# A change to a kernel

A Trainium2 kernel in raw Bass. Each change is traced through the code before it is run; then its result is given, and at the end why.

## The inputs

From the reference program:

~~~python
D_MODEL = 1024
BATCH = 1
SEQ = 256
DEPTH = 1
DEC_BATCH = 8
DEC_SEQ = 4
PAST_LEN = 2048
PAGE_SIZE = 128
D_PLE = 256
EPS = 1e-6
CONV_W = 4
W_LRU = D_MODEL
LRU_BLOCKS = 8
LRU_BW = W_LRU // LRU_BLOCKS
LRU_C = 8.0
D_INNER = 2 * D_MODEL
SSD_HEADDIM = 64
SSD_HEADS = D_INNER // SSD_HEADDIM
SSD_GROUPS = 8
SSD_HPG = SSD_HEADS // SSD_GROUPS
SSD_STATE = 128
SSD_GN = SSD_GROUPS * SSD_STATE
SSD_CONV_DIM = D_INNER + 2 * SSD_GN
SSD_CHUNK = 128
IN_COLS = 2 * W_LRU + D_INNER + SSD_CONV_DIM + SSD_HEADS + 2 * D_MODEL
N_EGROUPS = 4
EXP_PER_GROUP = 4
N_EXPERTS = N_EGROUPS * EXP_PER_GROUP
TOP_K = 2
D_FF_E = 512
kernel_name = 'hybrid_rglru_ssd_hmoe_step'
~~~

The reference program's inputs, by name, type and shape:

~~~text
x_prompt: float32 [1, 256, 1024]
x_sample: float32 [8, 4, 1024]
state_lru_h: float32 [1, 8, 1024]
state_lru_conv: float32 [1, 8, 3, 1024]
state_ssd: float32 [1, 8, 32, 64, 128]
state_ssd_conv: float32 [1, 8, 3, 4096]
p_prompt: float32 [1, 1, 256, 256]
p_sample: float32 [1, 8, 4, 256]
g_mix: float32 [1, 1024]
w_in: float32 [1, 1024, 10272]
lru_conv_w: float32 [1, 4, 1024]
lru_conv_b: float32 [1, 1024]
lru_wa: float32 [1, 8, 128, 128]
lru_ba: float32 [1, 1024]
lru_wx: float32 [1, 8, 128, 128]
lru_bx: float32 [1, 1024]
lru_lambda: float32 [1, 1024]
ssd_conv_w: float32 [1, 4, 4096]
ssd_conv_b: float32 [1, 4096]
ssd_dt_bias: float32 [1, 32]
ssd_A_log: float32 [1, 32]
ssd_D: float32 [1, 32]
ssd_norm_g: float32 [1, 2048]
w_br_lru: float32 [1, 1024, 1024]
w_br_ssd: float32 [1, 2048, 1024]
w_out: float32 [1, 1024, 1024]
g_ffn: float32 [1, 1024]
w_router_g: float32 [1, 1024, 4]
b_router_g: float32 [1, 4]
w_router_e: float32 [1, 1024, 16]
b_router_e: float32 [1, 16]
w1: float32 [1, 16, 1024, 512]
w3: float32 [1, 16, 1024, 512]
w2: float32 [1, 16, 512, 1024]
w_ple_proj: float32 [1, 256, 1024]
g_ple: float32 [1, 1024]
g_ple_gate: float32 [1, 1024]
w_ple_gate: float32 [1, 1024, 1024]
g_final: float32 [1024]
~~~

## The kernel

This version passes the check below. Parts that the changes do not touch are left out, as marked.

~~~python
from contextlib import ExitStack
import numpy as np
import concourse.bass as bass
from concourse import mybir
F32 = mybir.dt.float32
F32R = mybir.dt.float32r
I32 = mybir.dt.int32
ALU = mybir.AluOpType
ACT = mybir.ActivationFunctionType
AX = mybir.AxisListType
ds = bass.ds
P = 128
D = 1024
KC = D // P
NP = 256
NB, NT = 8, 4
NS = NB * NT
T = NP + NS
QC = 2
TOK = [(0, P), (P, P), (NP, NS)]
G = 8
H = 32
PAD = 3 + NP + NB * (3 + NT)
SMP = 3 + NP
CVW = PAD - 3
EPS = 1e-6
NE, NEG, EPG, FF = 16, 4, 4, 512
FC = FF // P
S = 64
XSTEPS = (2 * T - 1) // S
CPE = -(-T // S)
TB = 96
TK = [(0, TB), (TB, TB), (2 * TB, TB)]
BT = 4
SB = BT * S
LS = 2 * BT
NPR = 6
RING = 2 * NPR
O_LRU, O_LGATE, O_Z, O_XS = 0, 1024, 2048, 4096
O_B, O_C, O_DT, O_GA, O_GB = 6144, 7168, 8192, 8224, 9248
IN_COLS = 10272
C_SW, C_SB, C_LW, C_NG, C_GMIX, C_GFFN, C_GPLE, C_GPG, C_GFIN, C_LB, C_BA, C_BX, C_LAM, C_END = (
    0, 128, 160, 192, 208, 216, 224, 232, 240, 248, 256, 264, 272, 280)
K_ID, K_TRI, K_NEG, K_TRIS, K_NEGS, K_BM, K_TIE, K_ONE = 0, 128, 256, 384, 416, 448, 456, 460
K_IOTA = 588
K_ER, K_DR, K_LT, K_ROW = (K_IOTA + SB + 16 * i for i in range(4))
K_THR = K_ROW + 1
K_END = K_THR + CPE - 1
# ... lines 49 to 61 left out
    c[:, K_ER:K_ER + NE] = S * np.arange(NE) - 1
    c[:, K_DR:K_DR + NE] = (NE - 1) * S - S * np.arange(NE)
    c[:, K_LT:K_LT + 16] = (np.arange(4)[None, :] < np.arange(4)[:, None]).ravel()
    c[:, K_ROW] = np.arange(P) % S
    c[:, K_THR:K_END] = S * np.arange(1, CPE)
    return c
class Signal:
    def __init__(self, sem, per=0, credit=0):
        self.sem, self.per, self.credit = sem, per, credit
    def at(self, g, k):
        return g * self.per + (k + self.credit)
class Chain:
    def __init__(self, eng, sem):
        self.eng, self.sem, self.base, self.k, self.g, self.per = eng, sem, 0, 0, 0, 0
    def enter(self, g, per):
        self.base += self.k
        self.g, self.per, self.k = g, per, 0
    def enter_second(self, g, per):
        self.enter(g, per)
        self.base -= per
    def peel(self, g):
        self.g, self.k = g, 0
    def leave(self, steps):
        assert self.k <= self.per, (self.k, self.per)
        self.base += (steps - 1) * self.per + self.k
        self.g, self.per, self.k = 0, 0, 0
    def __call__(self, ins):
        self.k += 1
        ins.then_inc(self.sem, 1)
        self.eng.wait_ge(self.sem, self.g * self.per + (self.base + self.k))
    def tell(self, ins, sig, k):
        ins.then_inc(sig.sem, 1)
        self.eng.wait_ge(sig.sem, sig.at(self.g, k))
    def step(self, ins, steps, name):
        ins.then_inc(steps.sem, 1)
        self.eng.wait_ge(steps.sem, steps.at(name))
class Steps:
    def __init__(self, sem, names):
        self.sem, self.names = sem, list(names)
    def at(self, name):
        return self.names.index(name) + 1
def build(nc, a):
    with ExitStack() as ctx:
        def sb(name, shape):
            return ctx.enter_context(nc.sbuf_tensor(name, shape, F32))
        def sem(name):
            return ctx.enter_context(nc.semaphore(name))
        def sig(name, per=0, credit=0):
            return Signal(sem(name), per, credit)
        bank = [ctx.enter_context(nc.psum_tensor(f"bank{i}", [P, 512], F32)) for i in range(8)]
        bP, bT, bCB, bCU, bY, bYO = bank[0:2], bank[2], bank[3], bank[4], bank[5:7], bank[7]
        NSLOT = 12
        mixer, moe = ExitStack(), ExitStack()
        def sbm(name, shape):
            return mixer.enter_context(nc.sbuf_tensor(name, shape, F32))
        def sbe(name, shape, dt=F32):
            return moe.enter_context(nc.sbuf_tensor(name, shape, dt))
        wb = sb("wb", [P, 6, KC, P])
        wr = sb("wr", [P, KC, 20])
        cst = sb("cst", [P, K_END])
        par = sb("par", [P, C_END])
        xT = sb("xT", [P, KC, T])
        over_hT = ExitStack()
        hT = over_hT.enter_context(nc.sbuf_tensor("hT", [P, KC, T], F32))
        over_hT.close()
        hTR = ctx.enter_context(nc.sbuf_tensor("hTR", [P, KC, T], F32R))
# ... lines 128 to 138 left out
        TT = sb("TT", [P, T])
# ... lines 140 to 142 left out
        steps = ctx.enter_context(nc.sbuf_tensor("steps", [1, NE + XSTEPS + 1], I32))
        whi = [mixer.enter_context(nc.sbuf_tensor(f"whi{i}", [P, D], F32R)) for i in range(2)]
        wlo = [mixer.enter_context(nc.sbuf_tensor(f"wlo{i}", [P, D], F32R)) for i in range(2)]
        over_arena = ExitStack()
        arena = over_arena.enter_context(nc.sbuf_tensor("arena", [P, 7616], F32))
        over_arena.close()
        arenaR = mixer.enter_context(nc.sbuf_tensor("arenaR", [P, 7616], F32R))
# ... lines 150 to 152 left out
        h_hi = mixer.enter_context(nc.sbuf_tensor("h_hi", [P, KC, T], F32R))
        h_lo = mixer.enter_context(nc.sbuf_tensor("h_lo", [P, KC, T], F32R))
# ... lines 155 to 158 left out
        TM = sbm("TM", [P, 3, 3, H])
        cumT = sbm("cumT", [H, T])
        pads = [sbm(f"pad{i}", [P, PAD]) for i in range(5)]
        cv = [sbm(f"cv{i}", [P, PAD]) for i in range(2)]
        xbc = [sbm(f"xbc{i}", [P, T + 2 * NS * (i < 3)]) for i in range(4)]
        zs = sbm("zs", [P, 2, T])
# ... lines 165 to 173 left out
        br_lo = smalls.enter_context(nc.sbuf_tensor("br_lo", [P, 24, T], F32R))
# ... lines 175 to 183 left out
        AB = sbe("AB", [P, 2, 3])
# ... lines 185 to 191 left out
        br_hi = halves.enter_context(nc.sbuf_tensor("br_hi", [P, 24, T], F32R))
# ... lines 193 to 207 left out
        def wblk(s_):
            return wb[:, s_] if s_ < 6 else wb2[:, (s_ - 4) % 6]
        def wflat(s_):
            return wblk(s_).rearrange("p a b -> p (a b)")
        def wpair(m):
            if m < 3:
                return wb[:, 2 * m:2 * m + 2].rearrange("p u a b -> p (u a b)")
            if m < NPR:
                at = (2 * m - 4) % 6
                return wb2[:, at:at + 2].rearrange("p u a b -> p (u a b)")
            return (wb3a[:, m - NPR] if m < 8 else wb3[:, m - 8]).rearrange("p u a b -> p (u a b)")
# ... lines 219 to 253 left out
        XB = [0, 1, 2, 4, 5, 6, 7, 0]
        EB = [0, 1, 2, 4, 5, 6]
        R4 = [bT, bCB, bCU, bYO]
        bX, bG, bGT, bE = bank[0], bank[2], bank[3], bank[4]
        BACK = [bank[1], bank[5], bank[6], bank[7]]
        BR = UP = [(bP[0], bP[1]), (bY[0], bY[1])]
        BR_LO = [0, 4, 5, 1, 2, 3]
        def rv(o, n, pat=None, **kw):
            w = rt[:, o:o + n]
            return w.rearrange(pat, **kw) if pat else w
# ... lines 264 to 268 left out
        r_sl, r_ov = (rv(828 + 48 * i, 48, "p (c e) -> p c e", c=3) for i in range(2))
        r_pr = r_gt[:, 0:96].rearrange("p (i c e) -> p i c e", i=2, c=3)
        r_le = rt[0:1, 180:180 + XSTEPS * NE].rearrange("p (s e) -> p s e", s=XSTEPS)
        r_st = rt[0:1, 420:420 + XSTEPS]
        landed = [sem(f"landed{s}") for s in range(NSLOT)]
        used = [sem(f"used{s}") for s in range(NSLOT)]
        nload = [0] * NSLOT
        ncons = [0] * NSLOT
        d_cst, d_x, d_par, d_row, d_small, d_wdt, d_wr = (
            sem("d_cst"), sem("d_x"), sem("d_par"), sem("d_row"), sem("d_small"), sem("d_wdt"), sem("d_wr"))
        d_plr = sem("d_plr")
        d_out = sem("d_out")
        gate_landed = sem("gate_landed")
        sin_landed, state_out = sem("sin_landed"), sem("state_out")
        pe_pro = Steps(sem("pe_pro"), [f"x{k}" for k in range(KC)] + ["par", "hist", "rms", "dt", "atok", "cum", "tm"])
        act_pro = Steps(sem("act_pro"), [f"sq{k}" for k in range(KC)] + ["rs", "A"] + [f"hh{k}" for k in range(KC)] + ["z", "ln", "dte"])
        dve_pro = Steps(sem("dve_pro"), [f"x{k}" for k in range(KC)] + ["par", "hist"] + [f"hT{k}" for k in range(KC)]
                        + ["hl", "ax", "u", "soft", "aT", "atok", "cum", "dteT", "tm"])
        dve_ch, act_ch, pool_ch = sem("dve_ch"), sem("act_ch"), sem("pool_ch")
        w_large, w_small = sig("w_large", 10), sig("w_small", 10)
        projected = sig("projected", 10, 2)
        proj_free = sig("proj_free", 10, 2)
        pad_hist = sig("pad_hist", 5)
        conv_done = sig("conv_done", 5, 5)
        stashed = sig("stashed", 5, 5)
        silu_done = sig("silu_done", 4, 4)
        y_done = sig("y_done", 1, 1)
        T_ready, T_free = sig("T_ready", 9), sig("T_free", 9, 1)
        CU_ready, CU_free = sig("CU_ready", 6, 3), sig("CU_free", 6, 1)
        CB_ready, CB_free = sig("CB_ready", 2), sig("CB_free", 1, 1)
        Y_ready, Y_free = sig("Y_ready", 3), sig("Y_free", 3, 1)
        YO_ready, YO_free = sig("YO_ready", 1, 1), sig("YO_free", 1, 1)
        diff_ready = sig("diff_ready", 2)
        dg_ready = sig("dg_ready", 1)
        SN = [(bCU, CU_ready, CU_free, 5), (bT, T_ready, T_free, 9), (bCU, CU_ready, CU_free, 6), (bY[0], Y_ready, Y_free, 3)]
        masked = sig("masked", 3)
        decay_ready = sig("decay_ready", 3)
        W_ready = sig("W_ready", 3)
        xdte_ready = sig("xdte_ready", 3)
        bm_ready = sig("bm_ready", 1)
        stack_hi, stack_lo = sig("stack_hi", 2), sig("stack_lo", 2)
        sdec_ready = sig("sdec_ready", 2)
        lru_act = sig("lru_act", 1)
        m2_ready = sig("m2_ready", 1)
        m_ready = sig("m_ready", 1)
        gelu_ready = sig("gelu_ready", 1)
        lru_tail = sig("lru_tail", 1, 1)
# ... lines 316 to 342 left out
        LAST = [bank[i] for i in (0, 5, 6, 7, 2, 3, 1, 4)]
        GB = [bank[0], bank[5]]
        OUT = [bank[i] for i in (7, 2, 3, 1, 4, 6)]
# ... lines 346 to 370 left out
        BLOCKS = [(O_XS, 256), (O_XS + 128, 256), (O_B, 128), (O_C, 128), (O_LRU, 128),
                  (O_Z, 256), (O_Z + 128, 256), (O_LGATE, 128), (O_GA, 128), (O_GB, 128)]
        def branch_blocks(eng, split):
            with eng.Fori(0, 3) as i:
                for s in range(6):
                    split(i, s, (s + 2) % 6)
            for s in range(4):
                split(3, s, s + 2)
# ... lines 379 to 402 left out
            def load(s, dst, src):
                if nload[s] > 0:
                    sp_.wait_ge(used[s], nload[s])
                eng.dma_start(dst, src).then_inc(landed[s], 16)
                nload[s] += 1
# ... lines 408 to 441 left out
            def branch(j, o, free):
                for s, src in ((o, w_lru[:, :, ds(j * P, P)]), (o + 1, w_ssd[:, 0:8, ds(j * P, P)]),
                               (o + 2, w_ssd[:, 8:16, ds(j * P, P)])):
                    free(s)
                    eng.dma_start(wblk(s), src).then_inc(landed[s], 16)
            def last_step(s):
                if s < 5:
                    sp_.wait_ge(w_small.sem, w_small.at(G, s - 4))
# ... lines 450 to 461 left out
                def split_before(s):
                    sp_.wait_ge(b_small.sem, b_small.at(i, s + 1 - 6))
# ... lines 464 to 475 left out
            def expert_pair(i, e):
                if i < 4:
                    w, h = (w1, w3)[i % 2], i // 2
                    return w[e, :, 4 * h:4 * h + 4, :]
                return w2[e, :, 2 * (i - 4):2 * (i - 4) + 2, :]
            def pair_load(m, src):
                n = src.shape[1]
                eng.dma_start(wpair(m).rearrange("p (k f) -> p k f", k=n), src).then_inc(w_land[m], 16)
# ... lines 484 to 494 left out
            def pair_free(q, j, i):
                sp_.wait_ge(w_free.sem, w_free.at(q, 4 * j + (i // 2 + 1 if i < 4 else i - 1)))
# ... lines 497 to 527 left out
        def _(pool):
# ... lines 529 to 533 left out
            with pool.Fori(0, G) as g:
                ch.enter(g, 5)
                for i, (src, at) in enumerate(((cstS, 2 * g), (cstS, 2 * g + 1), (cstS, g + 16), (cstS, g + 24), (cstL, g))):
                    pool.wait_ge(conv_done.sem, g * 5 + (i + 1))
                    pool.wait_ge(stashed.sem, g * 5 + (i + 1))
                    v = pads[i][:, SMP:PAD].rearrange("p (b r) -> p b r", r=7)[:, :, 0:3]
                    ch.tell(eng.tensor_copy(v, src[:, :, ds(at, 1)].rearrange("p (b r) o -> p b (r o)", r=3)), pad_hist, i + 1)
                pool.wait_ge(CU_ready.sem, CU_ready.at(g, -3))
                ch.tell(eng.tensor_tensor(Dg, cumS.bitcast(F32).unsqueeze(1).to_broadcast([2 * H, 4, T]),
                                          eye2[:, ds(g * 4, 4)].unsqueeze(2).to_broadcast([2 * H, 4, T]), ALU.mult), dg_ready, 1)
                for i, (dst, at) in enumerate(((stS, 2 * g), (stS, 2 * g + 1), (stS, g + 16), (stS, g + 24), (stL, g))):
                    pool.wait_ge(proj_free.sem, proj_free.at(g, i + 1))
                    ch(eng.tensor_copy(dst[:, 0:3, ds(at, 1)].rearrange("p r o -> p (r o)"), pads[i][:, NP:NP + 3]))
                    v = pads[i][:, SMP:PAD].rearrange("p (b r) -> p b r", r=7)[:, :, 4:7]
                    ch.tell(eng.tensor_copy(dst[:, 3:27, ds(at, 1)].rearrange("p (b r) o -> p b (r o)", r=3), v), stashed, i + 1)
                for c, (t0, n) in enumerate(TOK):
# ... lines 550 to 585 left out
        def _(act):
# ... lines 587 to 597 left out
            act.wait_ge(pe_pro.sem, pe_pro.at("rms"))
            ch(act_f(rsP[:], bCB[:, 0:T], ACT.Ln, bias=EPS, scale=1.0 / D))
            ch.step(act_f(rsP[:], rsP[:], ACT.Exp, scale=-0.5), act_pro, "rs")
            act.wait_ge(d_small, 48)
            ch.step(act_f(Acol, hc[:, 1:2], ACT.Exp), act_pro, "A")
# ... lines 603 to 605 left out
            def large(g, b):
                act.wait_ge(landed[b % 10 % 5], g * 32 + 16 * (1 + b // 5))
                act_f(whi[b % 2][:], wflat(b % 10 % 5), ACT.Copy).then_inc(w_large.sem, 1)
            large(0, 0)
            large(0, 1)
            act.sem_inc(proj_free.sem, 2)
            act.wait_ge(dve_pro.sem, dve_pro.at("ax"))
            ch.step(act_f(sp[2], sp[1], ACT.Exp, scale=-1.0), act_pro, "z")
            act.wait_ge(dve_pro.sem, dve_pro.at("u"))
            ch.step(act_f(sp[4], sp[3], ACT.Ln), act_pro, "ln")
            act.wait_ge(dve_pro.sem, dve_pro.at("dteT"))
            ch.step(act_f(dteT, dteT, ACT.Exp), act_pro, "dte")
            act.sem_inc(silu_done.sem, 4)
            act.sem_inc(T_free.sem, 1)
            act.sem_inc(CB_free.sem, 1)
            def samples(v):
                return v.rearrange("p (b t) -> p b t", t=NT)
            def new_tokens(v, r0):
                return v[:, SMP:PAD].rearrange("p (b r) -> p b r", r=7)[:, :, r0:r0 + NT]
            def evac(g, i):
                act.wait_ge(projected.sem, projected.at(g, i + 1))
                large(g, i + 2)
                n = i % 10
                act.wait_ge(conv_done.sem, conv_done.at(g, i + 1 - 5 if i < 10 else n + 1))
                act.wait_ge(stashed.sem, stashed.at(g, i + 1 - 5 if i < 10 else n + 1))
                ch(act_f(pads[n][:, 3:SMP], bP[n % 2][:, 0:NP], ACT.Copy))
                ch.tell(act_f(new_tokens(pads[n], 3), samples(bP[n % 2][:, NP:T]), ACT.Copy), proj_free, i + 1)
            def root(g):
                act_f(rsg, rsg, ACT.Sqrt, bias=EPS, scale=1.0 / 256).then_inc(rs_ready.sem, 1)
            def group(g, first, last):
                def silu(i):
                    act.wait_ge(conv_done.sem, conv_done.at(g, i + 1))
                    ch(act_f(xbc[i][:, 0:NP], cv[i % 2][:, 0:NP], ACT.Silu))
                    if i < 3:
                        ch.tell(act_f(xbc[i][:, NP:NP + 3 * NS].rearrange("p (r b t) -> p r b t", r=3, t=NT),
                                      new_tokens(cv[i % 2], 0).unsqueeze(1).to_broadcast([P, 3, NB, NT]), ACT.Silu), silu_done, i + 1)
                    else:
                        ch.tell(act_f(samples(xbc[i][:, NP:T]), new_tokens(cv[i % 2], 0), ACT.Silu), silu_done, i + 1)
                def decay(c):
                    act.wait_ge(masked.sem, masked.at(g, c + 1))
                    t = tw[:, c, :] if c < 2 else tws[:]
                    ch.tell(act_f(t, t, ACT.Exp), decay_ready, c + 1)
                def raw(i, dst):
                    act.wait_ge(projected.sem, projected.at(g, i + 1))
                    large(g, i + 2)
                    ch.tell(act_f(dst, bP[i % 2][:, 0:T], ACT.Copy), proj_free, i + 1)
                def from_T(k, dst, n):
                    act.wait_ge(T_ready.sem, T_ready.at(g, k))
                    ch.tell(act_f(dst, bT[:, 0:n], ACT.Copy), T_free, k)
                act.wait_ge(YO_ready.sem, YO_ready.at(g, 0))
                act.wait_ge(y_done.sem, y_done.at(g, 0))
# ... lines 657 to 663 left out
                for j in range(2):
                    act.wait_ge(projected.sem, projected.at(g, 6 + j))
                    large(g, 7 + j)
                    if j == 0:
                        act.wait_ge(lru_tail.sem, lru_tail.at(g, 0))
                    ch.tell(act_f(zs[:, j, :], bP[(5 + j) % 2][:, 0:T], ACT.Silu), proj_free, 6 + j)
                act.wait_ge(Y_ready.sem, Y_ready.at(g, 1))
                ch(act_f(rr[:], bY[0][:, 0:T], ACT.Sigmoid, bias=par[:, ds(g + C_BA, 1)]))
                ch.tell(act_f(ii[:], bY[1][:, 0:T], ACT.Sigmoid, bias=par[:, ds(g + C_BX, 1)]), Y_free, 1)
                ch(act_f(TT[:], rr[:], ACT.Tanh, scale=kc2[:, 1, ds(g, 1)]))
                ch.tell(act_f(aS[:], rr[:], ACT.Exp, scale=kc2[:, 0, ds(g, 1)]), lru_act, 1)
                def decay_rows(c):
                    n = TOK[c][1]
                    act.wait_ge(diff_ready.sem, diff_ready.at(g, c))
                    for h in range(2):
                        p = slice(64 * h, 64 * h + 64)
                        ins = act_f(ex[p, :, P * (c - 1):P * (c - 1) + n],
                                    bCU[p, 0:4 * n].rearrange("p (j h q) -> p j h q", j=2, h=2)[:, :, h, :], ACT.Exp)
                    ch.tell(ins, CU_free, c + 1)
# ... lines 683 to 704 left out
                ch.tell(act_f(gl[:], gl[:], ACT.Gelu_apprx_tanh), gelu_ready, 1)
                ch(act_f(cv[1][:, 0:1], cv[1][:, 1:2], ACT.Silu))
                act.wait_ge(y_done.sem, y_done.at(g, 1))
                ch.tell(act_f(tw[:, :, 0:T], yb[:, ds(2 * g, 2), :], ACT.Square), sq_ready, 1)
# ... lines 709 to 713 left out
            evac(0, 1)
            ch.enter(0, 12)
            group(0, True, False)
            with act.Fori(1, G - 1) as g:
                ch.enter_second(g, 12)
                group(g, False, False)
            ch.peel(G - 1)
# ... lines 721 to 730 left out
            def branch_large(i, s, slot):
                act.wait_ge(landed[slot], i * 16 + 16 * (2 * G * (slot < 5) + (s + 2) // 6 + 1))
                act.wait_ge(b_done.sem, b_done.at(i, s + 1))
                act_f(whi[s % 2][:], wflat(slot), ACT.Copy).then_inc(b_large.sem, 1)
            branch_blocks(act, branch_large)
            act.wait_ge(gates_ready, 2)
            def square_x2(j):
                act.wait_ge(dve_mid.sem, dve_mid.at(f"x2_{j}"))
                ch.step(act_f(sq[:, j, :], xT[:, j, :], ACT.Square, scale=1.0 / 32), act_mid, f"sqf{j}")
            square_x2(0)
            square_x2(1)
# ... lines 742 to 757 left out
            act.wait_ge(pe_mid.sem, pe_mid.at("route"))
            ch.step(act_f(rsF[0:TB], bY[0][0:TB, 60:63], ACT.Sqrt, bias=EPS), act_mid, "rsq")
            act.wait_ge(dve_mid.sem, dve_mid.at("rsF"))
            def hi(i):
                c, hf = i // 2, i % 2
                act.wait_ge(pe_mid.sem, pe_mid.at(f"ht{i}"))
                ch.step(act_f(htok[:, c, 512 * hf:512 * hf + 512], R4[i % 4][0:TB, :], ACT.Identity, scale=rsF[0:TB, c:c + 1]), act_mid, f"hi{i}")
            for i in range(4):
                hi(i)
# ... lines 767 to 774 left out
            def x_out(u, n, b, dst):
                act.wait_ge(gathered.sem, n)
                act_f(dst[:, 2 * u:2 * u + 2, :].rearrange("p k s -> p (k s)"), b[:, :], ACT.Copy).then_inc(x_ready.sem, 1)
            for i in range(BT):
                x_out(i, i + 1, X0[i], xq[0])
            act.wait_ge(pe_mid.sem, pe_mid.at("erms"))
            ch(act_f(rs2, bank[6][:, 0:T], ACT.Ln, bias=EPS, scale=1.0 / D))
            ch.step(act_f(rs2, rs2, ACT.Exp, scale=-0.5), act_mid, "ers")
            act.wait_ge(pe_mid.sem, pe_mid.at("wrow"))
            ch(act_f(WABrow[:, 0, :], bank[7][:, 0:T], ACT.Copy))
# ... lines 785 to 798 left out
            for j in X3:
                act.wait_ge(dve_end.sem, dve_end.at(f"x3_{j}"))
                ch.step(act_f(sq[:, j, :], xT[:, j, :], ACT.Square, scale=1.0 / 32), act_end, f"sg{j}")
            ch(act_f(gl[:, 0:1], ones[:, 0:1], ACT.Ln))
            act.wait_ge(pe_end.sem, pe_end.at("grms"))
            ch(act_f(rs, bank[6][:, 0:T], ACT.Ln, bias=EPS))
            ch.step(act_f(rs, rs, ACT.Exp, scale=-0.5), act_end, "grs")
            def square_x4(j):
                act.wait_ge(dve_end.sem, dve_end.at(f"x4_{j}"))
                ch.step(act_f(sq[:, j, :], xT[:, j, :], ACT.Square, scale=1.0 / 32), act_end, f"sy{j}")
            for j in range(8):
                if j >= 1:
# ... lines 811 to 815 left out
            act.wait_ge(pe_end.sem, pe_end.at("yrms"))
            ch(act_f(rsy[:, 0:2], bank[0][:, T:T + 2], ACT.Sqrt, bias=EPS))
            ch.step(act_f(rsy[0:NS, 2:3], bank[0][0:NS, T + 2:T + 3], ACT.Sqrt, bias=EPS), act_end, "yrt")
            act.wait_ge(dve_end.sem, dve_end.at("yrs"))
            for c, (t0, n) in enumerate(TOK):
                ch.step(act_f(yrow[0:n, c, 0:512], OUT[2 * c][0:n, :], ACT.Identity, scale=rsy[0:n, c:c + 1]), act_end, f"out{2 * c}")
        @block.vector
        def _(dve):
            v = nc.vector
            ch = Chain(dve, dve_ch)
            for k in range(KC):
                dve.wait_ge(pe_pro.sem, pe_pro.at(f"x{k}"))
                v.tensor_copy(xT[:, k, :], bank[XB[k]][:, 0:T]).then_inc(dve_pro.sem, 1)
            dve.wait_ge(pe_pro.sem, pe_pro.at("par"))
            ch.step(v.tensor_copy(par[:], bank[4][:, 0:C_END]), dve_pro, "par")
            for i in range(5):
                ch(v.memset(pads[i][:, 0:3], 0.0))
            ch(v.memset(sp[0], 0.0))
            dve.wait_ge(pe_pro.sem, pe_pro.at("hist"))
# ... lines 835 to 839 left out
            def norm(dst, src, col, r, steps, name):
                for k in range(KC):
                    v.scalar_tensor_tensor(out=dst[:, k, :], in0=src[:, k, :], scalar=par[:, col + k:col + k + 1],
                                           in1=r, op0=ALU.mult, op1=ALU.mult).then_inc(steps.sem, 1)
                assert steps.at(f"{name}{KC - 1}") == steps.at(f"{name}0") + KC - 1
            dve.wait_ge(act_pro.sem, act_pro.at("rs"))
            norm(ya, xT, C_GMIX, rsP[:], dve_pro, "hT")
# ... lines 847 to 850 left out
            def small(g, b):
                s = b % 10 % 5
                dve.wait_ge(w_large.sem, w_large.at(g, b + 1))
                v.tensor_tensor(wlo[b % 2][:], wflat(s), whi[b % 2][:].bitcast(F32), ALU.subtract).then_inc(w_small.sem, 1)
# ... lines 855 to 858 left out
            ch(v.tensor_scalar(sp[0][0:H, 0:T], bank[4][0:H, 0:T], hc[:, 0:1], None, ALU.add))
            ch(v.tensor_scalar(sp[0][:, T:T + 8], par[:, C_LAM:C_LAM + 8], -1.0, None, ALU.mult))
            ch.step(v.scalar_tensor_tensor(out=sp[1], in0=sp[0], scalar=-1.0, in1=sp[0], op0=ALU.mult, op1=ALU.max), dve_pro, "ax")
            dve.wait_ge(act_pro.sem, act_pro.at("z"))
# ... lines 863 to 884 left out
            ct = cumT[:, NP:T].rearrange("p (b t) -> p b t", t=NT)
            ch.step(v.tensor_tensor(dteT[:, NP:T].rearrange("p (b t) -> p b t", t=NT), ct[:, :, NT - 1:NT].to_broadcast([H, NB, NT]),
                                    ct, ALU.subtract), dve_pro, "dteT")
            ch(v.tensor_copy(cumS, bank[6][0:2 * H, 0:T]))
            ch(v.tensor_tensor(cumS[H:2 * H, :], bank[6][H:2 * H, 0:T], cumS[H:2 * H, :].bitcast(F32), ALU.subtract))
            ch(v.tensor_copy(oneR, cst[0:2 * H, K_ONE:K_ONE + P]))
            ch(v.tensor_copy(eye2[0:H], ident[0:H, 0:H]))
            ch(v.tensor_copy(eye2[H:2 * H], ident[H:2 * H, H:2 * H]))
            dve.wait_ge(pe_pro.sem, pe_pro.at("tm"))
            tmb = bank[7][:, 0:9 * H].rearrange("p (k c h) -> p k c h", k=3, c=3)
            ch(v.tensor_copy(TM[:, :, 0:2, :].rearrange("p k c h -> p k (c h)"), tmb[:, :, 0:2, :].rearrange("p k c h -> p k (c h)")))
            ch.step(v.tensor_copy(TM[0:3 * NS, :, 2, :], tmb[0:3 * NS, :, 2, :]), dve_pro, "tm")
            dve.sem_inc(conv_done.sem, 5)
            dve.sem_inc(y_done.sem, 1)
            dve.sem_inc(CU_free.sem, 1)
            dve.sem_inc(Y_free.sem, 1)
            dve.sem_inc(YO_free.sem, 1)
            dve.sem_inc(lru_tail.sem, 1)
            def new_tokens(w):
                return w[:, SMP:PAD].rearrange("p (b r) -> p b r", r=7)[:, :, 0:NT]
            def samples(w):
                return w.rearrange("p (b t) -> p b t", t=NT)
            def conv(g, i, wcol, stride, bcol, at, n=0):
                dve.wait_ge(proj_free.sem, proj_free.at(g, i + 1 + 10 * n))
                dve.wait_ge(pad_hist.sem, pad_hist.at(g, i + 1 + 5 * n))
                dve.wait_ge(silu_done.sem, silu_done.at(g, i - 1 + 4 * n))
                x, y = pads[i], cv[i % 2]
                w = lambda k: par[:, ds(at + (wcol + k * stride), 1)]
                ch(v.tensor_scalar(y[:, 0:CVW], x[:, 0:CVW], w(0), par[:, ds(at + bcol, 1)], ALU.mult, ALU.add))
                for k in (1, 2):
                    ch(v.scalar_tensor_tensor(out=y[:, 0:CVW], in0=x[:, k:k + CVW], scalar=w(k), in1=y[:, 0:CVW],
                                              op0=ALU.mult, op1=ALU.add))
                if i < 4:
                    ch.tell(v.scalar_tensor_tensor(out=y[:, 0:CVW], in0=x[:, 3:3 + CVW], scalar=w(3), in1=y[:, 0:CVW],
                                                   op0=ALU.mult, op1=ALU.add), conv_done, i + 1 + 5 * n)
                else:
                    ch(v.scalar_tensor_tensor(out=u[:, 0:NP], in0=x[:, 3:3 + NP], scalar=w(3), in1=y[:, 0:NP],
                                              op0=ALU.mult, op1=ALU.add))
                    xs_ = x[:, SMP:PAD].rearrange("p (b r) -> p b r", r=7)[:, :, 3:7]
                    ch.tell(v.scalar_tensor_tensor(out=samples(u[:, NP:T]), in0=xs_, scalar=w(3), in1=new_tokens(y),
                                                   op0=ALU.mult, op1=ALU.add), conv_done, i + 1 + 5 * n)
            small(0, 2)
            conv(0, 0, C_SW, 32, C_SB, 0)
            small(0, 3)
            def norm_rows(g):
                dve.wait_ge(rs_ready.sem, rs_ready.at(g, 0))
                ch(v.reciprocal(rsg, rsg))
                for j in range(2):
                    t = yb[:, ds(2 * g + (j - 2), 1), :].rearrange("p o t -> p (o t)")
                    ch(v.scalar_tensor_tensor(out=t, in0=t, scalar=par[:, ds(2 * g + (C_NG + j - 2), 1)], in1=rsg,
                                              op0=ALU.mult, op1=ALU.mult))
            def group(g, first, last):
                def tokens(c):
                    n = TOK[c][1] if c < 2 else 3 * NS
                    dve.wait_ge(T_ready.sem, T_ready.at(g, c + 1))
                    ch(v.tensor_tensor(xdt[0:n, c, :].rearrange("p (h e) -> p h e", h=4), bT[0:n, 0:256].rearrange("p (h e) -> p h e", h=4),
                                       TM[0:n, 0, c, ds(g * 4, 4)].unsqueeze(2).to_broadcast([n, 4, 64]), ALU.mult))
                    ch.tell(v.tensor_copy(btok[0:n, c, :], bT[0:n, 256:384]), T_free, c + 1)
                def diff(c):
                    n = TOK[c][1]
                    t = tw[:, c, :] if c < 2 else tws[:]
                    dve.wait_ge(CU_ready.sem, CU_ready.at(g, c + 1))
                    ins = v.tensor_tensor(t.rearrange("p (h q) -> p h q", h=4), bCU[0:n, 0:4 * n].rearrange("p (h q) -> p h q", h=4),
                                          TM[0:n, 1, c, ds(g * 4, 4)].unsqueeze(2).to_broadcast([n, 4, n]), ALU.subtract)
                    ch.tell(ins, CU_free, 1) if c == 0 else ch.tell(ins, diff_ready, c)
                def weights(c):
                    t0, n = TOK[c]
                    t = tw[:, c, :] if c < 2 else tws[:]
                    dve.wait_ge(decay_ready.sem, decay_ready.at(g, c + 1))
                    dve.wait_ge(CB_ready.sem, CB_ready.at(g, 1))
                    t4 = t.rearrange("p (h q) -> p h q", h=4)
                    ch.tell(v.tensor_tensor(t4, t4, bCB[0:n, t0:t0 + n].unsqueeze(1).to_broadcast([n, 4, n]), ALU.mult), W_ready, c + 1)
                conv(g, 1, C_SW, 32, C_SB, 2 * g + 1)
                small(g, 4)
                conv(g, 2, C_SW, 32, C_SB, g + 16)
                small(g, 5)
                conv(g, 3, C_SW, 32, C_SB, g + 24)
                small(g, 6)
                conv(g, 4, C_LW, 8, C_LB, g)
                small(g, 7)
                tokens(0)
# ... lines 966 to 999 left out
                def new_states(k):
                    j, hf = k // 2, k % 2
                    b, ready, free, n = SN[k]
                    dve.wait_ge(ready.sem, ready.at(g, n))
                    dve.wait_ge(sdec_ready.sem, sdec_ready.at(g, j + 1))
                    t = Snew[:, j, 4 * hf:4 * hf + 4, :].rearrange("p b n -> p (b n)")
                    ch.tell(v.tensor_tensor(t, t, b[:, :], ALU.add), free, n)
# ... lines 1007 to 1011 left out
                h0 = h0T[:, :, ds(g, 1)].rearrange("p b o -> p (b o)")
                ch(v.tensor_tensor(rr[:, 0:NB], aS[:, NP:T:NT], h0, ALU.mult))
                ch(v.tensor_tensor(ii[:, NP:T:NT], ii[:, NP:T:NT], rr[:, 0:NB], ALU.add))
                ch(v.memset(aS[:, 0:1], 0.0))
                ch(v.memset(aS[:, NP:T:NT], 0.0))
                ch(v.tensor_tensor_scan(rr[:], aS[:], ii[:], 0.0, ALU.mult, ALU.add))
                dve.wait_ge(YO_ready.sem, YO_ready.at(g, 1))
                ch.tell(v.tensor_tensor(yot, bYO[:, 0:320].rearrange("p (j t) -> p j t", j=2), ex[:], ALU.mult), YO_free, 1)
                ch(v.tensor_tensor(yb[:, ds(2 * g, 2), P:T], yb[:, ds(2 * g, 2), P:T], yot, ALU.add))
                dve.wait_ge(proj_free.sem, proj_free.at(g, 7))
                ch.tell(v.tensor_tensor(yb[:, ds(2 * g, 2), :], yb[:, ds(2 * g, 2), :], zs[:], ALU.mult), y_done, 1)
                if not last:
                    small(g, 12)
                new_states(1)
                new_states(2)
                new_states(3)
                ch(v.tensor_copy(hfin[:, 0:1, ds(g, 1)].rearrange("p b o -> p (b o)"), rr[:, NP - 1:NP]))
                ch(v.tensor_copy(hfin[:, 1:9, ds(g, 1)].rearrange("p b o -> p (b o)"), rr[:, NP + NT - 1:T:NT]))
                if not last:
                    conv(g, 0, C_SW, 32, C_SB, 2 * g + 2, n=1)
                    small(g, 13)
                dve.wait_ge(gelu_ready.sem, gelu_ready.at(g, 1))
                ch.tell(v.tensor_tensor(ya[:, ds(g, 1), :].rearrange("p o t -> p (o t)"), rr[:], gl[:], ALU.mult), lru_tail, 1)
            ch.enter(0, 38)
            group(0, True, False)
            with dve.Fori(1, G - 1) as g:
                ch.enter_second(g, 38)
                group(g, False, False)
            ch.peel(G - 1)
            group(G - 1, False, True)
            norm_rows(G)
            dve.sem_inc(lru_tail.sem, 1)
            ch.leave(G)
            dve.sem_inc(b_small.sem, 6 + 2)
            dve.sem_inc(br_done.sem, 2)
            for t in range(6):
                y = (ya[:, 4 * t:4 * t + 4, :] if t < 2 else yb[:, 4 * t - 8:4 * t - 4, :])
                dve.wait_ge(br_large.sem, br_large.at(0, t + 1))
                if t == 3:
                    dve.wait_ge(state_out, 16 * 3 * G + 1)
                v.tensor_tensor(br_lo[:, 4 * BR_LO[t]:4 * BR_LO[t] + 4, :], y, br_hi[:, 4 * t:4 * t + 4, :].bitcast(F32), ALU.subtract).then_inc(br_small.sem, 1)
            def branch_step(i, n):
                def branch_small(s):
                    dve.wait_ge(b_large.sem, b_large.at(i, s + 3))
                    slot = (s + 2) % 6
                    v.tensor_tensor(wlo[s % 2][:], wflat(slot), whi[s % 2][:].bitcast(F32), ALU.subtract).then_inc(b_small.sem, 1)
                for s in range(3):
                    branch_small(s)
                if n == 6:
                    merge(i, 0)
# ... lines 1062 to 1066 left out
            def merge(i, jj):
                dve.wait_ge(gates_ready, 2)
                dve.wait_ge(b_done.sem, b_done.at(i, 3 * jj + 3))
                ch(v.tensor_tensor(u[:], BR[jj][0][:, 0:T], ga[:, ds(2 * i + jj, 1), :].rearrange("p o t -> p (o t)"), ALU.mult))
                ch(v.tensor_tensor(ii[:], BR[jj][1][:, 0:T], gb[:, ds(2 * i + jj, 1), :].rearrange("p o t -> p (o t)"), ALU.mult))
                ch.tell(v.tensor_tensor(mg[:, ds(2 * i + jj, 1), :].rearrange("p o t -> p (o t)"), u[:], ii[:], ALU.add), br_done, jj + 1)
            with dve.Fori(0, 3) as i:
                ch.enter(i, 4)
                branch_step(i, 6)
            ch.peel(3)
            branch_step(3, 4)
            ch.leave(4)
            def sum_x2(j):
                dve.wait_ge(act_mid.sem, act_mid.at(f"sqf{j}"))
                ins = v.tensor_copy(accf, sq[:, 0, :]) if j == 0 else v.tensor_tensor(accf, accf, sq[:, j, :], ALU.add)
                ch.step(ins, dve_mid, f"acc{j}")
            for j in range(8):
                dve.wait_ge(used[6 + j % 4], 1 + j // 4)
                ch.step(v.tensor_tensor(xT[:, j, :], xT[:, j, :], R4[j % 4][:, 0:T], ALU.add), dve_mid, f"x2_{j}")
                ch.step(v.tensor_scalar(xg[:, j, :], xT[:, j, :], par[:, C_GFFN + j:C_GFFN + j + 1], None, ALU.mult), dve_mid, f"xf{j}")
                if j > 0:
                    sum_x2(j - 1)
# ... lines 1089 to 1129 left out
            def match_slots(last):
                for c in range(3):
                    ch(v.tensor_scalar(eA[:, c, :], iota, AB[0:TB, 0, c:c + 1], None, ALU.is_equal))
                for c in range(3):
                    ch(v.scalar_tensor_tensor(out=pick[:, c, :], in0=iota, scalar=AB[0:TB, 1, c:c + 1], in1=eA[:, c, :],
                                              op0=ALU.is_equal, op1=ALU.add))
                last(v.tensor_scalar(AB[0:TB], AB[0:TB], -float(SB), None, ALU.add))
# ... lines 1137 to 1158 left out
            for k in range(KC):
                ch(v.scalar_tensor_tensor(out=eT[:, k, :], in0=eT[:, k, :], scalar=par[:, C_GPLE + k:C_GPLE + k + 1],
                                          in1=rs2, op0=ALU.mult, op1=ALU.mult))
            dve.wait_ge(act_mid.sem, act_mid.at("wrow"))
            dve.wait_ge(gathered.sem, BT)
            match_slots(lambda ins: ch.tell(ins, picked, 1))
            with dve.Fori(0, n_loops) as q:
                ch.enter(q, 3 * LS + 6 * 2)
                for j in range(LS):
                    for p in range(4):
# ... lines 1169 to 1186 left out
            for p in range(4):
# ... lines 1188 to 1191 left out
                for h in range(2):
                    j = p + 4 * h
                    v.tensor_scalar(hT[:, j, :], xT[:, j, :], par[:, C_GPG + j:C_GPG + j + 1], None, ALU.mult).then_inc(dve_end.sem, 1)
            dve.wait_ge(act_end.sem, act_end.at("grs"))
            def gate_in(j):
                dve.wait_ge(gate_done, j + 1)
                if j >= 2:
                    dve.wait_ge(act_end.sem, act_end.at(f"sig{j - 2}"))
                ch.step(v.tensor_tensor(gt[j % 2], GB[j % 2][:, 0:T], rs, ALU.mult), dve_end, f"t{j}")
            def gate_out(j):
                dve.wait_ge(act_end.sem, act_end.at(f"sig{j}"))
                ch(v.tensor_tensor(sgu, sg[j % 2], eT[:, j, :], ALU.mult))
                ch.step(v.tensor_tensor(xT[:, j, :], xT[:, j, :], sgu, ALU.add), dve_end, f"x4_{j}")
                ch.step(v.tensor_scalar(xg[:, j, :], xT[:, j, :], par[:, C_GFIN + j:C_GFIN + j + 1], None, ALU.mult), dve_end, f"xg{j}")
            def gate_sum(j):
                dve.wait_ge(act_end.sem, act_end.at(f"sy{j}"))
                ins = v.tensor_copy(accy, sq[:, 0, :]) if j == 0 else v.tensor_tensor(accy, accy, sq[:, j, :], ALU.add)
                ch.step(ins, dve_end, f"acc{j}")
# ... lines 1210 to 1222 left out
        def _(pe):
# ... lines 1224 to 1245 left out
            def rms(b, src, steps, names, order=range(KC)):
                for n, k in enumerate(order):
                    if names:
                        pe.wait_ge(names[0].sem, names[0].at(f"{names[1]}{k}"))
                    ins = mm(b[:, 0:T], ones, src[:, k, :], start=(n == 0), stop=(n == KC - 1))
                ins.then_inc(steps.sem, 1)
# ... lines 1252 to 1257 left out
            def proj(g, i):
                pe.wait_ge(w_small.sem, w_small.at(g, i + 1))
                pe.wait_ge(proj_free.sem, proj_free.at(g, i - 1))
                for k in range(KC):
                    hi, lo = (t[i % 2][:, k * P:(k + 1) * P] for t in (whi, wlo))
                    mm(bP[i % 2][:, 0:T], hi, h_hi[:, k, :], start=(k == 0), stop=False)
                    mm(bP[i % 2][:, 0:T], hi, h_lo[:, k, :], start=False, stop=False)
                    ins = mm(bP[i % 2][:, 0:T], lo, h_hi[:, k, :], start=False, stop=(k == KC - 1))
                ins.then_inc(projected.sem, 1)
# ... lines 1267 to 1292 left out
            def group(g, last):
                def token_major(c):
                    t0, n = TOK[c]
                    pe.wait_ge(T_free.sem, T_free.at(g, c))
                    for i in range(3):
                        if c < 2:
                            ins = tr(bT[0:n, i * P:(i + 1) * P], xbc[i][:, t0:t0 + n], ident)
                        else:
                            ins = tr(bT[0:3 * NS, i * P:(i + 1) * P], xbc[i][:, t0:t0 + 3 * NS], ident)
                    ins.then_inc(T_ready.sem, 1)
                def cum_rows(c):
                    t0, n = TOK[c]
                    pe.wait_ge(CU_free.sem, CU_free.at(g, c))
                    mm(bCU[:, 0:4 * n].rearrange("p (h q) -> p h q", h=4), oneR, Dg[:, :, t0:t0 + n],
                       start=True, stop=True).then_inc(CU_ready.sem, 1)
                def y_diag(c):
                    t0, n = TOK[c]
                    pe.wait_ge(W_ready.sem, W_ready.at(g, c + 1))
                    w = (tw[:, c, :] if c < 2 else tws[:]).rearrange("p (h q) -> p h q", h=4)
                    for j in range(2):
                        for h in range(2):
                            ins = mm(bY[j][64 * h:64 * h + 64, t0:t0 + n], xdt[0:n, c, (2 * j + h) * 64:(2 * j + h + 1) * 64],
                                     w[:, 2 * j + h, :], start=True, stop=True)
                    return ins
                def state_T(j, hf):
                    k = 5 + 2 * j + hf
                    if j == 0 and hf == 0:
                        pe.wait_ge(sin_landed, g * 32 + 32)
                    pe.wait_ge(T_free.sem, T_free.at(g, k - 1))
                    for b in range(4):
                        ins = tr(bT[:, b * P:(b + 1) * P], Sin[:, j, 4 * hf + b, :], ident)
                    ins.then_inc(T_ready.sem, 1)
                def y_state(j):
                    pe.wait_ge(T_free.sem, T_free.at(g, 6 + 2 * j))
                    for b in range(NB):
                        ins = mm(bYO[:, j * 160 + P + NT * b:j * 160 + P + NT * b + NT], sT[:, b, :],
                                 xbc[3][:, NP + NT * b:NP + NT * b + NT], start=True, stop=True)
                    return ins
                def new_states(k):
                    j, hf = k // 2, k % 2
                    b, ready, free, n = SN[k]
                    pe.wait_ge(free.sem, free.at(g, n - 1))
                    mm(b[:, :], xS[:, j * P:(j + 1) * P], Bm[:, 4 * hf:4 * hf + 4, :].rearrange("p b n -> p (b n)"),
                       start=True, stop=True).then_inc(ready.sem, 1)
                for i in range(2, 6):
                    proj(g, i)
                pe.wait_ge(silu_done.sem, silu_done.at(g, 4))
                pe.wait_ge(CB_free.sem, CB_free.at(g, 0))
                for c, (t0, n) in enumerate(TOK):
# ... lines 1342 to 1347 left out
                pe.wait_ge(gate_landed, g * 32 + 32)
                pe.wait_ge(conv_done.sem, conv_done.at(g, 5))
                pe.wait_ge(Y_free.sem, Y_free.at(g, 0))
                mm(bY[0][:, 0:T], wg[:, 0, :], u[:], start=True, stop=True)
# ... lines 1352 to 1423 left out
            def route(j):
                pe.wait_ge(dve_mid.sem, dve_mid.at(f"xf{j}"))
                for c, (t0, n) in enumerate(TK):
                    mm(bY[0][0:n, 20 * c:20 * c + 20], xg[:, j, t0:t0 + n], wr[:, j, :], start=False, stop=False)
# ... lines 1428 to 1463 left out
            def tokens_T(i):
                c, hf = i // 2, i % 2
                t0, n = TK[c]
                for k in range(4):
                    ins = tr(R4[i % 4][0:n, k * P:(k + 1) * P], xg[:, 4 * hf + k, t0:t0 + n], ident)
                ins.then_inc(pe_mid.sem, 1)
# ... lines 1470 to 1490 left out
            def gather(k, b):
                for c in range(3):
                    ins = mm(b[:, SB * (k % 2):SB * (k % 2) + SB], htok[:, c, k * P:(k + 1) * P], pick[:, c, :],
                             start=(c == 0), stop=(c == 2))
                return ins
            def put_back(p, banks):
                for h in range(2):
                    r = slice(S * h, S * h + S)
                    ins = mm(banks[h][:, 0:T], y_sb[r, p * P:(p + 1) * P], back_now[r, :], start=True, stop=True)
                ins.then_inc(cmb_ready.sem, 1)
# ... lines 1501 to 1571 left out
            def gate(j):
                if j % 2 == 0:
                    pe.wait_ge(w_land[j // 2], n_loops * (8 * LS) + 16)
                if j >= 2:
                    pe.wait_ge(dve_end.sem, dve_end.at(f"t{j - 2}"))
                w = wpair(j // 2).rearrange("p (k c) -> p k c", k=KC)[:, :, (j % 2) * P:(j % 2 + 1) * P]
                for n, k in enumerate(X3):
                    if j == 0:
                        pe.wait_ge(dve_end.sem, dve_end.at(f"hg{k}"))
                    ins = mm(GB[j % 2][:, 0:T], w[:, k, :], hT[:, k, :], start=(n == 0), stop=(n == KC - 1))
                ins.then_inc(gate_done, 1)
            def rows_out(j):
                pe.wait_ge(dve_end.sem, dve_end.at(f"xg{j}"))
                for c, (t0, n) in enumerate(TOK):
                    tr(OUT[2 * c + j // 4][0:n, (j % 4) * P:(j % 4 + 1) * P], xg[:, j, t0:t0 + n], ident)
# ... lines 1587 to 1596 left out
_INS = ["x_prompt", "x_sample", "state_lru_h", "state_lru_conv", "state_ssd", "state_ssd_conv", "p_prompt", "p_sample",
# ... lines 1598 to 1601 left out
_OUTS = [("y_prompt", (1, NP, D)), ("y_sample", (NB, NT, D)), ("new_lru_h_p", (1, 1, D)), ("new_lru_conv_p", (1, 1, 3, D)),
         ("new_ssd_p", (1, 1, H, 64, P)), ("new_ssd_conv_p", (1, 1, 3, 4096)), ("new_lru_h_s", (1, NB, D)),
         ("new_lru_conv_s", (1, NB, 3, D)), ("new_ssd_s", (1, NB, H, 64, P)), ("new_ssd_conv_s", (1, NB, 3, 4096))]
def kernel(**inputs):
# ... lines 1606 to 1611 left out
    for name in _INS + ["constants"]:
        x = constants() if name == "constants" else _np.ascontiguousarray(inputs[name])
        arrays[f"in_{name}"] = x
        aps[name] = nc.dram_tensor(f"in_{name}", x.shape, _mybir.dt.from_np(x.dtype), kind="ExternalInput").ap()
    for name, shape in _OUTS:
        aps[name] = nc.dram_tensor(f"out_{name}", shape, _mybir.dt.float32, kind="ExternalOutput").ap()
# ... lines 1618 to 1621 left out
~~~

## The check

Each version is built for the chip and then run in the instruction-level simulator with its race detector on. The run must end, and the outputs must be finite and agree with the reference within bounds. A version can fail by a data race, a semaphore race, a deadlock, NaN or inf, wrong values, a read of memory that it has not written, or a refusal by the build. The simulator fills memory that was never written with NaN and refuses most reads of bytes that still belong to an earlier tile.

## Change 1, to the kernel above

~~~diff
--- before.py
+++ after.py
@@ -82,7 +82,6 @@
     def peel(self, g):
         self.g, self.k = g, 0
     def leave(self, steps):
-        assert self.k <= self.per, (self.k, self.per)
         self.base += (steps - 1) * self.per + self.k
         self.g, self.per, self.k = 0, 0, 0
     def __call__(self, ins):
@@ -289,6 +288,7 @@
         projected = sig("projected", 10, 2)
         proj_free = sig("proj_free", 10, 2)
         pad_hist = sig("pad_hist", 5)
+        tap_ready = sig("tap_ready", 5)
         conv_done = sig("conv_done", 5, 5)
         stashed = sig("stashed", 5, 5)
         silu_done = sig("silu_done", 4, 4)
@@ -630,6 +630,14 @@
                 act.wait_ge(stashed.sem, stashed.at(g, i + 1 - 5 if i < 10 else n + 1))
                 ch(act_f(pads[n][:, 3:SMP], bP[n % 2][:, 0:NP], ACT.Copy))
                 ch.tell(act_f(new_tokens(pads[n], 3), samples(bP[n % 2][:, NP:T]), ACT.Copy), proj_free, i + 1)
+                r = i // 10
+                act.wait_ge(pad_hist.sem, pad_hist.at(g, n + 1 + 5 * r))
+                if n == 0:
+                    act.wait_ge(conv_done.sem, conv_done.at(g, 5 * r))
+                at, wcol, bcol = ((2 * g + 2 * r + n, C_SW, C_SB), (2 * g + 2 * r + n, C_SW, C_SB), (g + r + 16, C_SW, C_SB),
+                                  (g + r + 24, C_SW, C_SB), (g + r, C_LW, C_LB))[n]
+                act_f(cv[n % 2][:, 0:CVW], pads[n][:, 0:CVW], ACT.Identity, scale=par[:, ds(at + wcol, 1)],
+                      bias=par[:, ds(at + bcol, 1)]).then_inc(tap_ready.sem, 1)
             def root(g):
                 act_f(rsg, rsg, ACT.Sqrt, bias=EPS, scale=1.0 / 256).then_inc(rs_ready.sem, 1)
             def group(g, first, last):
@@ -905,12 +913,9 @@
             def samples(w):
                 return w.rearrange("p (b t) -> p b t", t=NT)
             def conv(g, i, wcol, stride, bcol, at, n=0):
-                dve.wait_ge(proj_free.sem, proj_free.at(g, i + 1 + 10 * n))
-                dve.wait_ge(pad_hist.sem, pad_hist.at(g, i + 1 + 5 * n))
-                dve.wait_ge(silu_done.sem, silu_done.at(g, i - 1 + 4 * n))
+                dve.wait_ge(tap_ready.sem, tap_ready.at(g, i + 1 + 5 * n))
                 x, y = pads[i], cv[i % 2]
                 w = lambda k: par[:, ds(at + (wcol + k * stride), 1)]
-                ch(v.tensor_scalar(y[:, 0:CVW], x[:, 0:CVW], w(0), par[:, ds(at + bcol, 1)], ALU.mult, ALU.add))
                 for k in (1, 2):
                     ch(v.scalar_tensor_tensor(out=y[:, 0:CVW], in0=x[:, k:k + CVW], scalar=w(k), in1=y[:, 0:CVW],
                                               op0=ALU.mult, op1=ALU.add))
@@ -1032,10 +1037,10 @@
                     small(g, 13)
                 dve.wait_ge(gelu_ready.sem, gelu_ready.at(g, 1))
                 ch.tell(v.tensor_tensor(ya[:, ds(g, 1), :].rearrange("p o t -> p (o t)"), rr[:], gl[:], ALU.mult), lru_tail, 1)
-            ch.enter(0, 38)
+            ch.enter(0, 33)
             group(0, True, False)
             with dve.Fori(1, G - 1) as g:
-                ch.enter_second(g, 38)
+                ch.enter_second(g, 33)
                 group(g, False, False)
             ch.peel(G - 1)
             group(G - 1, False, True)
~~~

### Trace

1. The hunks in order.
 - `leave` loses `assert self.k <= self.per`.
 - A new signal `tap_ready` has 5 increments per group and no credit.
 - `evac` on ACT gains a wait on `pad_hist`, a wait on `conv_done` for n == 0, and an ACT Identity from `pads[n][:, 0:CVW]` into `cv[n % 2][:, 0:CVW]`, with scale and bias from `par`.
 - `conv` on DVE loses three waits and its `tensor_scalar`, and waits on `tap_ready` instead.
 - The DVE chain period goes from 38 to 33.

2. Does the chain arithmetic hold? In the old `conv`, i < 4 made 3 counted calls and i = 4 made 4, so 16 per group. The new counts are 2 and 3, so 11. A loop trip has five convs (1, 2, 3, 4 and the next group's 0), and 38 - 5 = 33. `tell` does not touch `k`.

3. Why might the assertion go? The last group omits the next group's conv 0 and is followed by `norm_rows(G)`, which makes 3 counted calls. If a full trip is 38, the old peel gave 38 - 3 + 3 = 38 and the new one gives 33 - 2 + 3 = 34, which exceeds 33. Is the base then wrong? Waits in the peel use `g * per + base + k` with g = 7. After it, `leave(8)` adds `7 * 33 + 34`, which is exactly the count reached. The formula does not need k <= per.

4. Counts of `tap_ready`. ACT increments it once per evac: 0, 1, 2, 3, 4, then 10 and 11 standing for the next group's 0 and 1.
 - conv(0,0) waits for 1, conv(0,1) for 2, conv(0,4) for 5, and conv(0,0,n=1) for 6, which evac(0,10) supplies.
 - In trip g = 3, conv 1 waits for 17 and conv(n=1) for 21.
 - In g = 7, conv 4 waits for 40.
 - The ACT period of 12 confirms the set: five evacs, four silus, Sigmoid, Tanh and the one-column Silu make 12.
 - Only ACT increments this semaphore, and the Trainium skill's PSUM page calls ScalarE's queue strict FIFO. No other increment can meet a wait.

5. The parameter columns. For r = 0, n = 0, 1 give 2g and 2g+1; n = 2 gives g+16; n = 3 gives g+24; n = 4 gives g with `C_LW` and `C_LB`. These match the `conv` calls. For i = 10, 2g+2 matches `conv(..., 2 * g + 2, n=1)`; for i = 11, 2g+3 is conv 1 of group g+1. `par` is written at DVE step "par", and ACT passed `dve_pro.at("ax")`, which is later.

6. Operand legality and values. The ScalarE page gives `func(scale * in + bias)` with [128,1] pointers, and the code already uses such dynamic columns for `rr` and `TT`. Identity of w0*x + b equals the removed multiply-add up to rounding. PAD = 3 + 256 + 56 = 315 and CVW = 312, so the read stays inside `pads`.

7. Are all 312 columns of `pads[n]` written? Columns 0:3 come from the DVE memsets, before "ax". Columns 3:259 and the new tokens come from the two evac copies, each waited for by `ch` and `ch.tell`. The sample history comes from the pool, closed by `act.wait_ge(pad_hist.sem, pad_hist.at(g, n + 1 + 5 * r))`; for evac(3,10) that is 21, the pool's first copy of iteration 4.

8. Can anyone overwrite `pads[n]` while the tap reads it? The next evac and the pool's history copy both wait for `conv_done`, and that conv waited for `tap_ready`. DVE no longer waits for `proj_free` or `pad_hist` itself, but ACT waited for both before issuing the tap, so the order carries.

9. Reuse of `cv`. cv[0] in turn holds conv 0, 2, 4 and the next 0. Taps 2, 3 and 4 need silus 0, 1 and 2 finished. Each silu ends in `ch` or `ch.tell`, so ACT waits for its completion and program order suffices if silu(i-2) precedes evac(i). Lines 657 to 663, where those calls lie, are left out. For the next 0, the last reader is conv 4 on DVE; evac(g,10) waits for `conv_done.at(g, 5)` = 5g+10, which includes conv 4 of group g. evac(0,0) waits for 5, the initial credit.

10. Does the one-column Silu into `cv[1][:, 0:1]` destroy tap 1 of the next group? That needs evac(g,11) to come before it. In the passing kernel conv(g+1,1) wrote cv[1] after waiting for `proj_free` of evac 11, `pad_hist`, and a `silu_done` already reached by silu 3. DVE's preceding wait, `gelu_ready`, fires before this Silu. Had evac 11 stood earlier, that Silu would have been unordered with conv 1's write, and the detector would have objected. What can order them is an evac 11 placed after the Silu, whose `ch` is waited for, for instance through its `proj_free`. The tap therefore follows it.

11. Deadlock at evac(g,10)? It now needs the pool in iteration g+1, so ACT's later work must not feed the rest of pool iteration g.
 - Before the new wait, evac(g,10) has already issued `large(g, 12)` and raised `proj_free`, so PE and `small(g, 12)` are released.
 - Visible work after it may include Gelu, the one-column Silu and Square. Gelu feeds DVE's `lru_tail`, which the old DVE reached only after waiting for this same `pad_hist`. Hence pool iteration g could not depend on `lru_tail` of g.
 - `conv_done` for conv 4 depends on evac 4, which is earlier.
 - Lines 550 to 585 and 683 to 704 are left out, so the pool's tail and ACT's order there are not fully checked.

12. Startup and early evacs. The pool's first five copies wait only for credits in g = 0, so evac(0,0) and evac(0,1) proceed. evac(g,2) waits for 5g+3, which the pool gives after conv 2 and stash 2 of g-1. evac(g,11) already holds ACT until the pool is in iteration g+1. No loop appears.

13. The removed `silu_done` wait. It guarded cv against silu(i-2); that guard moves to ACT's own order from step 9. DVE's writes to `u` in conv 4 lose no ordering, since `tap_ready` comes after `proj_free` of the same evac.

14. Weighing. No fault is established on the printed lines. The riskiest access is the tap write into `cv[n % 2]`, closed by the new `conv_done` wait for n == 0 and otherwise by silus that ACT waits for. The remaining doubt is the new ACT wait on `pad_hist` at evac(g,10), whose neighbours are partly unseen, and the unseen silu/evac interleaving. The forecast is a pass.

Verdict before the run: it passes the check (chance of passing: 76 in 100).

### Result

The version passed the check.

## Why change 1 passed

A near version deadlocked:

~~~text
DeadlockException: Deadlock detected!
simulate(): machine quiescent with 6 timeline(s) still parked — deadlock:
  Core 0: DVE waits for an instruction of its own.
  The program has branches, so an instruction said to be still to come may never run.
  Core 0: DVE is stuck at I-6557 (FusedRegOps, just before kernel.py:921): dve_ch (Sem139) is 95 and must be >= 100. DVE I-2609 (TensorScalarPtr, kernel.py:921) adds 1 on each pass of its loop, and DVE is stuck in that loop at I-6557; 164 more instructions would add to it.
[cut]
~~~

From that version to this one:

~~~diff
--- before.py
+++ after.py
@@ -83,5 +83,4 @@
         self.g, self.k = g, 0
     def leave(self, steps):
-        assert self.k <= self.per, (self.k, self.per)
         self.base += (steps - 1) * self.per + self.k
         self.g, self.per, self.k = 0, 0, 0
@@ -1039,8 +1038,8 @@
                 dve.wait_ge(gelu_ready.sem, gelu_ready.at(g, 1))
                 ch.tell(v.tensor_tensor(ya[:, ds(g, 1), :].rearrange("p o t -> p (o t)"), rr[:], gl[:], ALU.mult), lru_tail, 1)
-            ch.enter(0, 38)
+            ch.enter(0, 33)
             group(0, True, False)
             with dve.Fori(1, G - 1) as g:
-                ch.enter_second(g, 38)
+                ch.enter_second(g, 33)
                 group(g, False, False)
             ch.peel(G - 1)
~~~

The easiest break was the DVE chain period. `Chain` waits for `self.g * self.per + (self.base + self.k)`, so `per` must equal the increments of one middle trip. Removing one counted `tensor_scalar` from each of five convs leaves 38 - 5 = 33, and `ch.enter_second(g, 33)` keeps wait and count level.

The near version kept 38. In trip g = 1 `enter_second` still balances. In trip g = 2 the target is 5 too high: the message has `dve_ch` at 95 and needing 100, at the conv's scalar-tensor line, likely the first counted call of that trip.

The assertion had to go with it: the peeled group makes 33 - 2 + 3 = 34 counted calls on the printed lines, above 33. Neither the waits nor `leave` need k <= per.

Memory holds because ACT takes over the waits. The tap waits for `pad_hist`, and for n == 0 for `conv_done.at(g, 5 * r)`, which is 5g+10 at evac(g,10), so conv 4 has finished with `cv[0]`. DVE then waits for `tap_ready`. The deciding rule is the code's counting; the message confirms it.

On a chip. No chip run of this version is shown, and a pass in the simulator leaves that open.

The trace in hindsight. The forecast was right. Steps 2 and 3 decided the counting; steps 8 and 9 the buffers.

Step 12 is false: "evac(g,11) already holds ACT until the pool is in iteration g+1". Its `conv_done` and `stashed` targets are 5g+7, met by conv 1 and the second stash of group g; only the new `pad_hist` wait, 5g+7 of the pool's own count, reaches iteration g+1.

Step 9's silu order, step 10's placing of evac 11 and step 11's pool tail rested on left-out lines. The pass settles the deadlock and race doubts in the simulator only.

To carry over. When counted instructions leave a loop whose semaphore targets are g times a fixed period, recount one middle trip and compute the second and third trips' waits. Check separately whether an assertion about a peeled trip is needed by the arithmetic.
